# A change to a kernel

A Trainium2 kernel in Tile. Each change is traced through the code before it is run; then its result is given, and at the end why.

## The inputs

From the reference program:

~~~python
D_MODEL = 1024
BATCH = 1
SEQ = 1024
DEPTH = 2
HEAD_DIM = 64
M_HEADS = 4
M_DIM = 64
CONV_WIDTH = 4
CHUNK = 128
S_HEADS = 8
S_KV_HEADS = 2
WINDOW = 128
D_HEADS = 4
D_QK = 32
D_V = 64
Q_BLOCK = 128
ROPE_THETA = 10000.0
D_FF = 4 * D_MODEL
EPS = 1e-6
M_WIDTH = M_HEADS * M_DIM
S_WIDTH = S_HEADS * HEAD_DIM
S_KV_WIDTH = S_KV_HEADS * HEAD_DIM
D_QK_WIDTH = D_HEADS * 2 * D_QK
D_WIDTH = D_HEADS * D_V
MIX_WIDTH = M_WIDTH + S_WIDTH + D_WIDTH
SPLIT_SIZES = (M_WIDTH, M_WIDTH, M_WIDTH, M_WIDTH, M_HEADS, M_HEADS,
               S_WIDTH, S_KV_WIDTH, S_KV_WIDTH,
               D_QK_WIDTH, D_QK_WIDTH, D_WIDTH)
IN_WIDTH = sum(SPLIT_SIZES)
kernel_name = 'hybrid_mlstm_swa_diffattn_block'
_drawn_inputs = setup_inputs
def setup_inputs(seed: int = 0) -> dict:
    key = jax.random.key(seed)
    ks = jax.random.split(key, 21)
    f32 = jnp.float32
    def nrm(k, shape, scale):
        return jax.random.normal(k, shape, f32) * scale
    def gain(k, shape):
        return 1.0 + 0.02 * jax.random.normal(k, shape, f32)
    return {
        'x': jax.random.normal(ks[0], (BATCH, SEQ, D_MODEL), f32),
        'w_in': nrm(ks[1], (DEPTH, D_MODEL, IN_WIDTH), D_MODEL ** -0.5),
        'conv_w': nrm(ks[2], (DEPTH, CONV_WIDTH, 2 * M_WIDTH), CONV_WIDTH ** -0.5),
        'conv_b': nrm(ks[3], (DEPTH, 2 * M_WIDTH), 0.01),
        'i_bias': nrm(ks[4], (DEPTH, M_HEADS), 0.1),
        'f_bias': 3.0 + nrm(ks[5], (DEPTH, M_HEADS), 0.5),
        'm_norm_g': gain(ks[6], (DEPTH, M_WIDTH)),
        'sinks': nrm(ks[7], (DEPTH, S_HEADS), 0.5),
        'lam_q1': nrm(ks[8], (DEPTH, D_QK), 0.1),
        'lam_k1': nrm(ks[9], (DEPTH, D_QK), 0.1),
        'lam_q2': nrm(ks[10], (DEPTH, D_QK), 0.1),
        'lam_k2': nrm(ks[11], (DEPTH, D_QK), 0.1),
        'sub_g': gain(ks[12], (DEPTH, D_V)),
        'w_out': nrm(ks[13], (DEPTH, MIX_WIDTH, D_MODEL), MIX_WIDTH ** -0.5),
        'w_up': nrm(ks[14], (DEPTH, D_MODEL, D_FF), D_MODEL ** -0.5),
        'w_down': nrm(ks[15], (DEPTH, D_FF, D_MODEL), D_FF ** -0.5),
        'g_pre_mix': gain(ks[16], (DEPTH, D_MODEL)),
        'g_post_mix': gain(ks[17], (DEPTH, D_MODEL)),
        'g_pre_mlp': gain(ks[18], (DEPTH, D_MODEL)),
        'g_post_mlp': gain(ks[19], (DEPTH, D_MODEL)),
    }
def setup_inputs(seed=0):
    import zlib
    import numpy as np
    out = dict(_drawn_inputs(seed))
    spreads = {}
    factors = {'conv_b': 8.0,
     'i_bias': 64.0,
     'm_norm_g': 15.801,
     'sinks': 34.022,
     'sub_g': 13.056,
     'g_post_mix': 2.798,
     'g_pre_mlp': 3.265,
     'g_post_mlp': 3.481}
    for name, (base, spread) in spreads.items():
        noise = np.random.default_rng([zlib.crc32(name.encode()), seed]).standard_normal(out[name].shape)
        drawn = base * np.exp(spread * noise) if base else spread * noise
        out[name] = __import__('jax').numpy.asarray(drawn.astype(out[name].dtype))
    for name, factor in factors.items():
        out[name] = (out[name] * factor).astype(out[name].dtype)
    return out
~~~

## The kernel

This version passes the check below. Parts that the changes do not touch are left out, as marked.

~~~python
import math
from contextlib import ExitStack, nullcontext
import numpy as np
import concourse.bass as bass
import concourse.tile as tile
from concourse import mybir
from concourse._compat import with_exitstack
F32 = mybir.dt.float32
F32R = mybir.dt.float32r
BF16 = mybir.dt.bfloat16
AF = mybir.ActivationFunctionType
ALU = mybir.AluOpType
AX = mybir.AxisListType
P = 128
T = 1024
DM = 1024
DFF = 4096
DEPTH = 2
EPS = 1e-6
NEG = -1e30
POS = 1e30
NT = T // P
EARLY = 100000
PB_IB, PB_FB, PB_SINK, PB_MG, PB_SUBG, PB_LAM = 0, 4, 8, 16, 272, 336
PB_W = 464
@with_exitstack
def hybrid_kernel(ctx: ExitStack, tc: tile.TileContext, x_in, w_t, w_g, w_v, w_out, w_up, w_down,
                  pb, cv, gains, g_mlp, rope_t, masks, out):
    nc = tc.nc
    PSUM = bass.MemoryType.PSUM
    tc.cur_priority = 100000
    cst = ctx.enter_context(tc.tile_pool(name="cst", bufs=1))
    sm = ctx.enter_context(tc.tile_pool(name="sm", bufs=1))
    st = ctx.enter_context(tc.tile_pool(name="st", bufs=3))
    st8 = ctx.enter_context(tc.tile_pool(name="st8", bufs=5))
    pools = {}
    def pool(tag, bufs, space=None):
        kw = {} if space is None else {"space": space}
        pools[tag] = ctx.enter_context(tc.tile_pool(name="p_" + tag, bufs=bufs, **kw))
    pool("big", 6)
    pool("whl", 2)
    pool("wd", 4)
    pool("ws", 4)
    pool("e", 4)
    pool("at", 2)
    pool("pt", 2)
    pool("ev", 6)
    pool("raw", 2)
    pool("od", 3)
    pool("ys", 1)
    pool("mo", 1)
    pool("yy", 2)
    pool("mm", 2, PSUM)
    pool("ad", 2, PSUM)
    pool("as", 2, PSUM)
    pool("pvd", 1, PSUM)
    pool("pvs", 1, PSUM)
    dr = ctx.enter_context(tc.tile_pool(name="dr", bufs=2, space=bass.MemoryType.DRAM))
    nc.scalar.preload_act_table_set("natural_log_exp_and_others")
    def new(tag, shape, name, dt=F32):
        return pools[tag].tile(list(shape), dt, name=name, tag=tag)
    def BIG(name, dt=F32R):
        return new("big", (P, 4096), name, dt)
    def BIG3(name, dt=F32R):
        return BIG(name, dt).rearrange("p (t c) -> p t c", t=4)
    def EV(name, dt=F32, shape=(P, 512)):
        return new("ev", shape, name, dt)
    def PS(tag, name):
        return new(tag, (P, 512), name)
    def ahead(n):
        return tc.high_priority(offset=n) if n else nullcontext()
    def split(hi, lo, src):
        nc.scalar.copy(hi, src)
        nc.vector.tensor_sub(lo, src, hi.bitcast(F32))
    def load_split(hi, lo, src):
        raw = lo.bitcast(F32)
        nc.sync.dma_start(raw, src)
        nc.scalar.copy(hi, raw)
        nc.vector.tensor_sub(lo, raw, hi.bitcast(F32))
    def load_w(hi, lo, src, step, gain=None):
        for c in range(0, hi.shape[1], step):
            with ahead(1000):
                r = new("raw", (P, step), "rw")
                nc.sync.dma_start(r, src[:, c:c + step])
            with ahead(1000):
                if gain is None:
                    split(hi[:, c:c + step], lo[:, c:c + step], r)
                    continue
                for j in range(step // P):
                    cs, rj, g = slice(c + j * P, c + j * P + P), r[:, j * P:j * P + P], gain[:, c // P + j:c // P + j + 1]
                    nc.scalar.activation(hi[:, cs], rj, AF.Copy, scale=g)
                    nc.vector.scalar_tensor_tensor(out=lo[:, cs], in0=rj, scalar=g, in1=hi[:, cs].bitcast(F32),
                                                   op0=ALU.mult, op1=ALU.subtract)
    x_tiles = {}
    def load_x(t):
        with ahead(5000):
            x_tiles[t] = new("e", (P, DM), "xt")
            nc.sync.dma_start(x_tiles[t], x_in[t * P:(t + 1) * P, :])
    load_x(0)
    mk = cst.tile([P, 5 * P], F32, name="mk")
    with ahead(5000):
        nc.sync.dma_start(mk[:, 0:P], masks[:, 0:P])
    nc.sync.dma_start(mk[:, P:5 * P], masks[:, P:5 * P])
    ident = mk[:, 0:P]
    tri_u = mk[:, P:2 * P]
    sel_l = mk[:, 2 * P:3 * P]
    jj = mk[:, 3 * P:4 * P]
    m_st = mk[:, 4 * P:5 * P]
    mdif = cst.tile([P, 512], F32, name="mdif")
    nc.vector.memset(mdif[:, 0:384], 0.0)
    nc.sync.dma_start(mdif[:, 384:512], masks[:, 6 * P:7 * P])
    m_swa = cst.tile([P, 2 * P], F32, name="m_swa")
    nc.sync.dma_start(m_swa, masks[:, 5 * P:7 * P])
    m_cur = m_swa[:, P:2 * P]
    mhalf = cst.tile([P, 8], F32, name="mhalf")
    nc.vector.memset(mhalf, -0.5)
    def rstd_of(ss, n, eps=EPS):
        rs = st.tile([P, n], F32, name="rs", tag="rs")
        nc.gpsimd.tensor_scalar(rs, ss, eps, None, ALU.add)
        nc.gpsimd.tensor_tensor(out=rs, in0=rs, in1=mhalf[:, 0:n], op=ALU.pow)
        return rs
    def rstd_row(src):
        junk = EV("junk", BF16, (P, 1024))
        ss = st.tile([P, 1], F32, name="ss", tag="ss")
        nc.scalar.activation(junk, src, AF.Square, scale=1.0 / 32.0, accum_out=ss)
        return rstd_of(ss, 1)
    def pre_norm_transpose(src, g, h, hT, lT, t):
        rs = rstd_row(src)
        if g is None:
            nc.scalar.activation(h, src, AF.Copy, scale=rs)
        else:
            scale_gain(h, src, rs, g)
        transpose_split(h, hT, lT, t)
    def transpose_split(h, hT, lT, t):
        for b in range(2):
            tr = PS("as", "tr")
            for j in range(4):
                k = b * 4 + j
                nc.tensor.transpose(tr[:, j * P:(j + 1) * P], h[:, k * P:(k + 1) * P], ident)
            split(hT[:, t, b * 512:(b + 1) * 512], lT[:, t, b * 512:(b + 1) * 512], tr)
    def load_gain(dst, l, j):
        nc.scalar.dma_start(dst, gains[l, j:j + 1, :].partition_broadcast(P))
    def load_gain_halves(l, j):
        gs = []
        for hf in range(2):
            g = EV("gh")
            nc.scalar.dma_start(g, gains[l, j:j + 1, hf * 512:(hf + 1) * 512].partition_broadcast(P))
            gs.append(g)
        return gs
    def scale_gain(out, src, rs, g):
        if not isinstance(g, list):
            nc.vector.scalar_tensor_tensor(out=out, in0=src, scalar=rs, in1=g, op0=ALU.mult, op1=ALU.mult)
            return
        for hf in range(2):
            hs = slice(hf * 512, (hf + 1) * 512)
            nc.vector.scalar_tensor_tensor(out=out[:, hs], in0=src[:, hs], scalar=rs, in1=g[hf], op0=ALU.mult, op1=ALU.mult)
    hT = [BIG3(f"hT{i}") for i in range(2)]
    lT = [BIG3(f"lT{i}") for i in range(2)]
# ... lines 159 to 169 left out
    def first_norm(t):
        if t not in x_tiles:
            load_x(t)
        pre_norm_transpose(x_tiles[t], g0, x_tiles[t], hT[t // 4], lT[t // 4], t % 4)
    first_norm(0)
    x_cur = x_in
    for l in range(DEPTH):
        lam_init = 0.8 - 0.6 * math.exp(-0.3 * l)
        last_layer = l == DEPTH - 1
        pbt = sm.tile([P, PB_W], F32, name="pbt")
        nc.scalar.dma_start(pbt, pb[l:l + 1, :].partition_broadcast(P))
        cvt = sm.tile([P, 4, 5], F32, name="cvt")
        nc.scalar.dma_start(cvt, cv[l])
        lamp = EV("lamp", F32, (P, 2, 32))
        nc.vector.tensor_mul(lamp, pbt[:, PB_LAM:PB_LAM + 64].rearrange("p (a b) -> p a b", a=2),
                             pbt[:, PB_LAM + 64:PB_LAM + 128].rearrange("p (a b) -> p a b", a=2))
        lams = sm.tile([P, 2], F32, name="lams")
        nc.vector.tensor_reduce(out=lams, in_=lamp, axis=AX.X, op=ALU.add)
        lame = sm.tile([P, 2], F32, name="lame")
        nc.scalar.activation(lame, lams, AF.Exp)
        nlam = sm.tile([P, 1], F32, name="nlam")
        nc.vector.tensor_sub(nlam, lame[:, 1:2], lame[:, 0:1])
        nc.vector.tensor_scalar(nlam, nlam, -lam_init, None, ALU.add)
        nsk = sm.tile([P, 8], F32, name="nsk")
        nc.vector.tensor_scalar(nsk, pbt[:, PB_SINK:PB_SINK + 8], -1.0, None, ALU.mult)
        subg = pbt[:, PB_SUBG:PB_SUBG + 64]
        nc.vector.tensor_scalar(subg, subg, 1.0 - lam_init, 8.0, ALU.mult, ALU.mult)
        d_rope = [dr.tile([8, 16, 2, 2, T], F32, name=f"d_rope{i}") for i in range(2)]
        s_ropeq = dr.tile([8, 32, 2, 2, T], F32, name="s_ropeq")
        s_ropek = dr.tile([2, 32, 2, 2, T], F32, name="s_ropek")
        m_qk = dr.tile([NT, P, 4, P], F32, name="m_qk")
        m_v = dr.tile([T, 390], F32, name="m_v")
        m_g = dr.tile([T, 256], F32, name="m_g")
        m_rows = dr.tile([NT, 2, 4, P], F32, name="m_rows")
        mix_d = dr.tile([2, P, T], F32, name="mix_d")
        x_mid = dr.tile([T, DM], F32, name="x_mid")
        x_new = dr.tile([T, DM], F32, name="x_new") if not last_layer else out
        def proj_tiles(*groups):
            wts = []
            for idx, _, _, _, wtag in groups:
                for i in idx:
                    if wtag == "whl":
                        w = new("whl", (P, 2, 1024), "wt", F32R)
                        hi, lo = w[:, 0], w[:, 1]
                    else:
                        hi, lo = (new(wt_, (P, 1024), "wt", F32R) for wt_ in wtag)
                    load_w(hi, lo, w_t[l, i], 512)
                    wts.append((hi, lo))
            for half in range(2):
                wi = iter(wts)
                for idx, evac, tables, rtag, _ in groups:
                    if tables is not None:
                        with ahead(1000):
                            tab = new(rtag[1], (P, 2, 512), "tab")
                            nc.sync.dma_start(tab, rope_t[tables, :, :, half * 512:(half + 1) * 512])
                    qs = []
                    for i in idx:
                        hi, lo = next(wi)
                        q = PS("mm", "pt")
                        n = 0
                        for k in range(8):
                            kc = slice(k * P, (k + 1) * P)
                            for a, b in ((hi[:, kc], hT[half][:, :, kc]), (hi[:, kc], lT[half][:, :, kc]),
                                         (lo[:, kc], hT[half][:, :, kc])):
                                nc.tensor.matmul(q, lhsT=a, rhs=b, start=n == 0, stop=n == 23)
                                n += 1
                        qs.append(q)
                        if tables is None:
                            with ahead(1000):
                                evac(i, half, q)
                    if tables is not None:
                        with ahead(1000):
                            evac(half, qs, tab, rtag[0])
        def hi_lo(r, store):
            hi = r[:, 0].bitcast(F32R)
            nc.scalar.copy(hi, r[:, 1])
            store(0)
            nc.vector.tensor_sub(r[:, 1], r[:, 1], r[:, 0])
            store(1)
        def rope_pair(d, h0, nh, low_first=False):
            def f(half, qs, tab, tag):
                qa, qb = qs
                c, sn = tab[:, 0], tab[:, 1]
                hs = slice(half * 512, (half + 1) * 512)
                ra, rb = (new(tag, (P, 2, 512), "rot") for _ in range(2))
                t = EV("t")
                nc.vector.tensor_mul(ra[:, 1], qa, c)
                nc.vector.tensor_mul(rb[:, 1], qa, sn)
# ... lines 258 to 265 left out
        def rope_single(d):
            def f(half, qs, tab, tag):
                q, = qs
                c, sn = tab[:, 0], tab[:, 1]
                hs = slice(half * 512, (half + 1) * 512)
                r = new(tag, (P, 2, 512), "rot")
                t = EV("t")
                nc.vector.tensor_mul(r[:, 1], q, c)
                nc.vector.tensor_mul(t[0:64], q[64:128], sn[64:128])
# ... lines 275 to 277 left out
                def store(s_):
                    for x_ in range(2):
                        nc.sync.dma_start(d[:, :, x_, s_, hs].rearrange("h p n -> (h p) n"), r[x_ * 64:(x_ + 1) * 64, s_])
# ... lines 281 to 283 left out
        gi = sm.tile([P, 4, NT], F32, name="gi")
        gf = sm.tile([P, 4, NT], F32, name="gf")
# ... lines 286 to 289 left out
        def nat_mm(q, t, w_of, n):
            i = 0
            for k in range(8):
                lh = hT[t // 4][:, t % 4, k * P:(k + 1) * P]
                ll = lT[t // 4][:, t % 4, k * P:(k + 1) * P]
                wh, wl = w_of(k)
                for a, b in ((lh, wh), (lh, wl), (ll, wh)):
                    nc.tensor.matmul(q[:, 0:n], lhsT=a, rhs=b, start=i == 0, stop=i == 23)
                    i += 1
        def g2(t):
            q = PS("mm", "pg")
            nat_mm(q, t, lambda k: (wg[k][:, 0], wg[k][:, 1]), 392)
            with ahead(EARLY):
                nc.vector.tensor_add(gi[:, :, t], q[:, 0:4], pbt[:, PB_IB:PB_IB + 4])
                nc.vector.tensor_add(gf[:, :, t], q[:, 4:8], pbt[:, PB_FB:PB_FB + 4])
                qs_ = q[:, 8:136].rearrange("p (h c) -> p h c", h=2)
                vs = v6s[:, t].rearrange("p (h c) -> p h c", h=2)
                split(vs[:, :, 0:64], vs[:, :, 64:128], qs_)
                qd_ = q[:, 136:392].rearrange("p (h c) -> p h c", h=4)
                split(v6d[:, t, :, 0:64], v6d[:, t, :, 64:128], qd_)
        def sc32(name):
            return sm.tile([P, 32], F32, name=name)
        def v3(a):
            return a.rearrange("p (h c) -> p h c", h=4)
        em, ws, dec, u_g = sc32("em"), sc32("ws"), sc32("dec"), sc32("u_g")
        def gating():
            gif = gi.rearrange("p h c -> p (h c)")
            gff = gf.rearrange("p h c -> p (h c)")
            gt_ = EV("gtmp")
            free = iter(range(0, 512, 32))
            def tmp(n=1):
                o = next(free)
                for _ in range(n - 1):
                    next(free)
                return gt_[:, o:o + 32 * n]
# ... lines 325 to 336 left out
            nc.tensor.transpose(put[0:32, 0:P], u_g, ident)
            ut = EV("ut", F32, (32, P))
            nc.vector.tensor_copy(ut, put[0:32, 0:P])
            cmt = EV("cmt", F32, (32, P))
            nc.vector.tensor_tensor_scan(out=cmt, data0=ut, data1=ut, initial=-3e38, op0=ALU.max, op1=ALU.max)
            pcm = PS("as", "pcm")
# ... lines 343 to 354 left out
            mbig = tmp()
            nc.vector.tensor_max(v3(mbig), mprev, rep[:, 1])
            mx_g = tmp()
            nc.vector.tensor_max(v3(mx_g), mprev, v3(bcum[:, 1]))
            nmx = tmp()
            nc.vector.tensor_scalar(nmx, mx_g, -1.0, None, ALU.mult)
            amp = tmp()
            nc.vector.tensor_add(v3(amp), mprev, v3(nmx))
            nc.vector.tensor_add(em, bcum[:, 0], mx_g)
            nc.vector.tensor_scalar(em, em, -87.0, None, ALU.max)
            nc.scalar.activation(em, em, AF.Exp, scale=-1.0)
            nc.vector.tensor_sub(ws, u_g, mbig)
            nc.scalar.activation(ws, ws, AF.Exp)
            nc.vector.tensor_sub(v3(dec), mprev, v3(mbig))
            nc.scalar.activation(dec, dec, AF.Exp)
            prw = PS("as", "prw")
            nc.tensor.transpose(prw[0:32, 0:P], nmx, ident)
            nc.tensor.transpose(prw[0:32, P:2 * P], amp, ident)
            rows = EV("rows", F32, (32, 2, P))
            nc.vector.tensor_copy(rows.rearrange("p a c -> p (a c)"), prw[0:32, 0:2 * P])
            for a in range(2):
                for h in range(4):
                    nc.sync.dma_start(m_rows[:, a, h if a == 0 else (h % 2) * 2 + h // 2, :], rows[h * NT:(h + 1) * NT, a])
        dst = {}
        def diff_load(h, hf):
            ks = []
            if hf == 0:
                k_ = new("wd", (P, 2, 512), "ks", F32R)
                src = d_rope[1][2 * h:2 * h + 2, :, :, :, 0:512]
                nc.sync.dma_start(k_[0:32].bitcast(F32), src[:, :, :, 0].rearrange("m p x n -> (p x) m n"))
                nc.sync.dma_start(k_[32:96].bitcast(F32), src.rearrange("m p x s n -> (p x s) m n"))
                ks = [k_[:, m] for m in range(2)]
            else:
                for m in range(2):
                    k_ = new("wd", (P, T), "ks", F32R)
                    src = d_rope[1][2 * h + m]
                    nc.sync.dma_start(k_[0:32].bitcast(F32), src[:, :, 0].rearrange("p x n -> (p x) n"))
                    nc.sync.dma_start(k_[32:96].bitcast(F32), src.rearrange("p x s n -> (p x s) n"))
                    ks.append(k_)
            q_ = new("wd", (P, 2, 512), "qs", F32R)
            src = d_rope[0][2 * h:2 * h + 2, :, :, :, hf * 512:(hf + 1) * 512]
            nc.sync.dma_start(q_[0:32].bitcast(F32), src[:, :, :, 1].rearrange("m p x n -> (p x) m n"))
            nc.sync.dma_start(q_[32:96].bitcast(F32), src.rearrange("m p x s n -> (p x s) m n"))
            return ks, q_
        drd = {}
        def dtag(k, h, g):
            return "as" if h * 4 + g < 11 and k >= 2 else "ad"
        def diff1(h, g, opnd, i):
            ks, qs = opnd
            es = dst.setdefault((h, g), [])
            if i == 0:
                drd[h, g] = st8.tile([P, 2, 2], F32, name="rd", tag="rd")
            rd = drd[h, g][:, i]
            q = 2 * g + i
            L = (q + 1) * P
            nch = (L + 511) // 512
            den = st.tile([P, 2], F32, name="den", tag="den")
            emap = []
            for m in range(2):
                e = new("e", (P, T), "e")
                nb = st.tile([P, 2], F32, name="nb", tag="nb")
                for c in range(nch):
# ... lines 417 to 420 left out
                    nc.tensor.matmul(sp[:, 0:w], lhsT=qs[0:96, m, (q % 4) * P:(q % 4 + 1) * P],
                                     rhs=ks[m][0:96, c0:c0 + w], start=True, stop=True)
                    mask = mdif[:, 512 - n:512] if c == nch - 1 else mdif[:, 0:1].broadcast_to([P, 512])
                    nc.vector.tensor_tensor_reduce(out=e[:, c0:c0 + n], in0=sp[:, 0:n], in1=mask,
# ... lines 425 to 430 left out
            r1 = st.tile([P, 1], F32, name="r1", tag="r1")
# ... lines 432 to 436 left out
        def diff2(h, g):
            es = dst[h, g]
            pv = PS("pvd", "pv")
            for kp in range(g + 1):
# ... lines 441 to 449 left out
                at = new("at", (P, 2, 512), "at", F32R)
                split(at[:, 0], at[:, 1], tr)
                for j in range(2):
                    kb = 2 * kp + j
                    for s in range(2):
                        nc.tensor.matmul(pv[:, 0:256], lhsT=v6d[:, kb, h], rhs=at[:, s, j * 256:(j + 1) * 256],
                                         start=kb == 0 and s == 0, stop=kb == 2 * g + 1 and s == 1)
            ot = new("od", (P, 256), "ot")
            nc.scalar.copy(ot, pv[:, 0:256])
            dst[h, g] = ot
        def diff3(h, g):
            ot = dst[h, g]
            nat = PS(dtag(3, h, g), "nat")
            for i in range(2):
                nc.tensor.matmul(nat[:, i * P:(i + 1) * P], lhsT=ot[:, i * P:(i + 1) * P], rhs=jj, start=True, stop=True)
            ss = st.tile([P, 2], F32, name="ss2", tag="ss2")
            on = new("od", (P, 256), "on")
            for i in range(2):
                nc.scalar.activation(on[:, 128 + i * 64:192 + i * 64], nat[:, i * P:i * P + 64], AF.Square,
                                     scale=drd[h, g][:, i, 0:1], accum_out=ss[:, i:i + 1])
            rs = rstd_of(ss, 2, 64 * EPS)
            nc.gpsimd.tensor_mul(rs, rs, drd[h, g][:, :, 0])
            for i in range(2):
                nc.vector.scalar_tensor_tensor(out=on[:, i * 64:(i + 1) * 64], in0=nat[:, i * P:i * P + 64],
                                               scalar=rs[:, i:i + 1], in1=subg, op0=ALU.mult, op1=ALU.mult)
            dst[h, g] = on
        def diff4(h, g):
            on = dst[h, g]
            tb = PS(dtag(4, h, g), "tb")
            for i in range(2):
                nc.tensor.transpose(tb[0:64, i * P:(i + 1) * P], on[:, i * 64:(i + 1) * 64], ident)
            o = new("od", (P, 256), "oo")
            nc.scalar.copy(o[0:64], tb[0:64, 0:256])
            nc.sync.dma_start(mix_d[h // 2, (h % 2) * 64:(h % 2) * 64 + 64, g * 256:(g + 1) * 256], o[0:64])
        mxs = {}
        def mx_tile(grp, t):
            if (grp, t) not in mxs:
                mxs[grp, t] = new("e", (P, 2, 4, P), "mxl", F32R)
            return mxs[grp, t]
        sst = {}
        sop = {}
        ptn = [0]
        def swa_load(kv, hf):
            if hf == 0:
                kk = []
                for s_ in range(2):
                    k_ = new("ws", (P, T), "kk", F32R)
                    for j in range(2):
                        nc.sync.dma_start(k_[j::2].bitcast(F32), s_ropek[kv, :, :, s_].rearrange("p x n -> (p x) n"))
                    kk.append(k_)
                sop["k"] = kk
            qq = []
            for pr in range(2):
                w = new("ws", (P, 2, 512), "qq", F32R)
                h0 = kv * 4 + pr * 2
                nc.sync.dma_start(w.bitcast(F32), s_ropeq[h0:h0 + 2, :, :, :, hf * 512:(hf + 1) * 512]
                                  .rearrange("m p x s n -> (p x s) m n"))
                qq.append(w)
            sop["q"] = qq
        def swa1(kv, i):
# ... lines 510 to 512 left out
            nsink = nsk[:, kv * 4:kv * 4 + 4]
            k0 = max(i - 1, 0) * P
            n = P if i == 0 else 2 * P
            mask = m_cur if i == 0 else m_swa
            e = new("pt", (P, 4, 256), "es")
            sst[kv, i] = e
            nb = st.tile([P, 4], F32, name="nb4", tag="nb4")
            es_ = st.tile([P, 4], F32, name="es4", tag="es4")
            den = st.tile([P, 4], F32, name="den4", tag="den4")
            for pr in range(2):
                sp = PS("as", "ss")
                pp = slice(pr * 2, pr * 2 + 2)
                for m in range(2):
                    o = sp[:, m * 256:(m + 1) * 256]
                    for s in range(2):
                        nc.tensor.matmul(o, lhsT=qq[pr][:, m, (i % 4) * P:(i % 4 + 1) * P],
                                         rhs=kk[s][:, k0:k0 + 256], start=s == 0, stop=s == 1)
                for m in range(2):
                    hh = pr * 2 + m
# ... lines 532 to 538 left out
            nc.vector.tensor_sub(es_, nb, nsink)
            nc.scalar.activation(es_, es_, AF.Exp)
            nc.vector.tensor_add(den, den, es_)
            nc.vector.reciprocal(den, den)
            for hh in range(4):
                if hh == 0:
                    nc.scalar.activation(e[:, hh, 0:n], e[:, hh, 0:n], AF.Copy, scale=den[:, hh:hh + 1])
                else:
                    nc.vector.tensor_scalar(e[:, hh, 0:n], e[:, hh, 0:n], den[:, hh:hh + 1], None, ALU.mult)
        def swa2(kv, i):
            e = sst[kv, i]
            pv = PS("pvs", "pvs")
            nb_ = 1 if i == 0 else 2
            for j in range(nb_):
                kb = i if i == 0 else i - 1 + j
                tr = PS("as", "trs")
                for hh in range(4):
                    nc.tensor.transpose(tr[:, hh * P:(hh + 1) * P], e[:, hh, j * P:(j + 1) * P], ident)
                pt = sb_pt[ptn[0] % 2]
                ptn[0] += 1
                split(pt[:, 0], pt[:, 1], tr)
                for s in range(2):
                    nc.tensor.matmul(pv, lhsT=v6s[:, kb, kv * P:(kv + 1) * P], rhs=pt[:, s],
                                     start=j == 0 and s == 0, stop=j == nb_ - 1 and s == 1)
            y = new("ys", (64, 512), "ys")
            nc.scalar.copy(y, pv[64:128])
            y4 = y.rearrange("p (a b c) -> p a b c", a=2, b=2)
            p4 = pv.rearrange("p (a b c) -> p a b c", a=2, b=2)
            yy = new("yy", (P, 2, P), "yy")
            for b in range(2):
                nc.vector.tensor_add(yy[b * 64:(b + 1) * 64], y4[:, :, b, :], p4[0:64, :, b, :])
            mx = mx_tile(kv, i)
            k0 = 2 if kv == 0 else 0
            split(mx[:, 0, k0:k0 + 2], mx[:, 1, k0:k0 + 2], yy)
        zprev = {}
        def sigmoid(s, y):
            nc.vector.tensor_scalar(s, y, -44.0, None, ALU.max)
            nc.scalar.activation(s, s, AF.Exp, scale=-1.0)
            nc.scalar.activation(s, s, AF.Ln, bias=1.0)
            nc.scalar.activation(s, s, AF.Exp, scale=-1.0)
        def conv_evac(i, half, q):
            j = i - 9
            z = EV("z", F32, (P, 515))
            if half == 0:
                nc.gpsimd.memset(z[:, 0:3], 0.0)
            else:
                nc.scalar.copy(z[:, 0:3], zprev[j])
            nc.scalar.copy(z[:, 3:515], q)
            y = EV("yc")
            nc.scalar.activation(y, q, AF.Identity, scale=cvt[:, j, 3:4], bias=cvt[:, j, 4:5])
            if half == 0:
                zp = sm.tile([P, 3], F32, name=f"zp{j}")
                nc.scalar.copy(zp, z[:, 512:515])
                zprev[j] = zp
            for w in range(3):
                nc.vector.scalar_tensor_tensor(out=y, in0=z[:, w:w + 512], scalar=cvt[:, j, w:w + 1], in1=y,
                                               op0=ALU.mult, op1=ALU.add)
            s = EV("sg")
            sigmoid(s, y)
            if j >= 2:
# ... lines 599 to 603 left out
        def nat_group(idx, evac):
            wv = []
            for j in range(2):
                w = new("whl", (P, 2, 1024), "wv", F32R)
                load_w(w[:, 0], w[:, 1], w_v[l, idx, :, 1024 * j:1024 * j + 1024], 512)
                wv.append(w.rearrange("p s (k c) -> p s k c", k=4))
            for t in range(NT):
                q = PS("mm", "pn")
                nat_mm(q, t, lambda k: (wv[k // 4][:, 0, k % 4], wv[k // 4][:, 1, k % 4]), 256)
                with ahead(1000):
                    evac(t, q[:, 0:256])
        def mv_evac(t, q):
            y = EV("mv")[:, 0:390]
            y4 = y.rearrange("p (a b n) -> p a b n", a=2, b=3)
            nc.gpsimd.memset(y4[:, :, 1], 0.0)
            nc.gpsimd.memset(y4[:, :, 0:3:2, 64:65], 1.0)
            nc.scalar.copy(y4[:, :, 0:3:2, 0:64], q.rearrange("p (a b n) -> p a b n", a=2, b=2))
            nc.sync.dma_start(m_v[t * P:(t + 1) * P, :], y)
        def mo_evac(t, q):
            y = EV("mo")[:, 0:256]
            sigmoid(y, q)
            nc.vector.tensor_mul(y, y, pbt[:, PB_MG:PB_MG + 256])
            nc.sync.dma_start(m_g[t * P:(t + 1) * P, :], y)
        mst = {}
        def mlstm_init():
            b0 = BIG("mb0", F32)
            b1 = BIG("mb1", F32)
            mst["qk"] = [b0[:, j * 512:(j + 1) * 512].rearrange("p (j n) -> p j n", j=4) for j in range(2)]
            mst["qbd"] = [b0[:, 1024 + j * 512:1536 + j * 512].rearrange("p (a b n) -> p a b n", a=2, b=2) for j in range(2)]
            mst["rb"] = [b0[:, 2048 + j * 512:2560 + j * 512].rearrange("p (h n) -> p h n", h=4) for j in range(2)]
            mst["v1"] = [b0[:, 3072 + j * 390:3462 + j * 390].rearrange("p (a b n) -> p a b n", a=2, b=3) for j in range(2)]
            mst["ai"] = [b1[:, j * 256:(j + 1) * 256].rearrange("p (a n) -> p a n", a=2) for j in range(2)]
            mst["wk"] = [b1[:, 512 + j * 256:768 + j * 256].rearrange("p (h n) -> p h n", h=4) for j in range(2)]
            mst["sg"] = [b1[:, 1024 + j * 256:1280 + j * 256] for j in range(2)]
            mst["hm"] = [b1[:, 1536 + j * 512:2048 + j * 512].rearrange("p (s h n) -> p s h n", s=2, h=4) for j in range(2)]
            mst["out"] = new("mo", (P, 2, T), "mo")
            mst["stt"] = b1[:, 3072:3332].rearrange("p (a b n) -> p a b n", a=2, b=2)
            nc.gpsimd.memset(mst["stt"], 0.0)
            for j in range(2):
                for b in range(2):
                    nc.gpsimd.memset(mst["qbd"][j][(1 - b) * 64:(2 - b) * 64, :, b, :], 0.0)
        def mlstm1(c):
            cc = slice(c * P, (c + 1) * P)
            qk, qbd, rb, v1, ai, sg = (mst[n][c % 2] for n in ("qk", "qbd", "rb", "v1", "ai", "sg"))
            nc.sync.dma_start(qk, m_qk[c])
            for b in range(2):
# ... lines 650 to 666 left out
            if c < NT - 1:
                kn = PS("ad", "kn")
                for p_ in range(2):
                    nc.tensor.transpose(kn[:, p_ * P:(p_ + 1) * P], qk[:, 2 + p_], ident)
                nc.vector.tensor_mul(mst["wk"][c % 2], kn[:, 0:256].rearrange("p (h n) -> p h n", h=4),
                                     v3(ws)[:, :, c:c + 1].broadcast_to([P, 4, 64]))
        def mlstm2(c):
            rb, v1, ai, wk, hm, sg = (mst[n][c % 2] for n in ("rb", "v1", "ai", "wk", "hm", "sg"))
            stt = mst["stt"]
            nat = PS("pvd", "natm")
            for p_ in range(2):
# ... lines 678 to 684 left out
            if c < NT - 1:
# ... lines 686 to 690 left out
                for p_ in range(2):
                    for b in range(2):
                        rr = slice(b * 64, b * 64 + 64)
                        nc.vector.scalar_tensor_tensor(out=stt[rr, p_, b], in0=stt[rr, p_, b],
                                                       scalar=v3(dec)[rr, p_ * 2 + b, c:c + 1],
# ... lines 696 to 698 left out
            dn = st.tile([P, 4], F32, name="dn", tag="dn")
# ... lines 700 to 702 left out
            ss = st.tile([P, 4], F32, name="ss4", tag="ss4")
            nc.vector.tensor_mul(hm[:, 0], natv[:, :, 0:64], dn.unsqueeze(2).broadcast_to([P, 4, 64]))
            nc.scalar.activation(hm[:, 1], hm[:, 0], AF.Square, scale=0.125)
            nc.vector.tensor_reduce(out=ss, in_=hm[:, 1], axis=AX.X, op=ALU.add)
            rs = rstd_of(ss, 4)
            nc.vector.tensor_mul(hm[:, 0], hm[:, 0], rs.unsqueeze(2).broadcast_to([P, 4, 64]))
            nc.vector.tensor_mul(hm[:, 0], hm[:, 0], sg.rearrange("p (h n) -> p h n", h=4))
        def mlstm3(c):
            hm = mst["hm"][c % 2]
            tb = PS("ad", "tbm")
            for p_ in range(2):
                nc.tensor.transpose(tb[:, p_ * P:(p_ + 1) * P],
                                    hm[:, 0, 2 * p_:2 * p_ + 2].rearrange("p h n -> p (h n)"), ident)
            nc.scalar.copy(mst["out"][:, :, c * P:(c + 1) * P], tb[:, 0:256].rearrange("p (k n) -> p k n", k=2))
        mix_kt = (6, 7, 2, 3, 4, 5, 0, 1)
        def out_group(k0, slots, first, fin):
            wo = []
            nk = 4
            for k in range(nk):
                if slots[k] == "whl":
                    w = new("whl", (P, 2, DM), "wo", F32R)
                    hi, lo = w[:, 0], w[:, 1]
                else:
                    hi = new(slots[k], (P, DM), "woh", F32R)
                    lo = new(slots[k], (P, DM), "wol", F32R)
                kt = mix_kt[k0 + k]
                load_w(hi, lo, w_out[l, kt * P:(kt + 1) * P, :], 512)
                wo.append((hi, lo))
            for t in range(NT):
                ts = slice(t * P, (t + 1) * P)
                mx = mxs[k0 // 4, t]
                with ahead(EARLY):
                    if k0 == 0:
                        load_split(mx[:, 0, 0:2], mx[:, 1, 0:2], mix_d[:, :, ts].rearrange("k p n -> p k n"))
                    else:
                        split(mx[:, 0, 2:4], mx[:, 1, 2:4], mst["out"][:, :, ts])
                for n in range(2):
                    q = PS("mm", "po")
                    i = 0
                    for k in range(nk):
                        for a, b in ((0, 0), (0, 1), (1, 0)):
                            mm = nc.tensor.matmul(q, lhsT=mx[:, a, k], rhs=wo[k][b][:, n * 512:(n + 1) * 512],
                                                  start=i == 0, stop=i == 3 * nk - 1)
                            i += 1
                    if fin is not None and n == 0 and t >= 2:
                        with ahead(1000), tc.issue_after(mm.ins):
                            fin[1](t - 2)
                    a = acc[t // 4][:, t % 4, n * 512:(n + 1) * 512]
                    with ahead(EARLY):
                        if first:
                            nc.scalar.copy(a, q)
                        else:
                            nc.vector.tensor_add(a, a, q)
                if fin is not None:
                    with ahead(1000):
                        fin[0](t)
            if fin is not None:
                with ahead(1000):
                    for t in range(NT - 2, NT):
                        fin[1](t)
        def sdest(i):
            return (s_ropek, 0) if i == 8 else (s_ropeq, (i - 4) * P)
# ... lines 765 to 782 left out
        def e_swa():
            ssteps = [(kv, i) for kv in range(2) for i in range(NT)]
            for i in range(len(ssteps) + 1):
                if i < len(ssteps):
                    swa1(*ssteps[i])
                if i >= 1:
                    swa2(*ssteps[i - 1])
                yield
        def e_mlstm():
            mlstm_init()
            for c in range(NT + 2):
                if c < NT:
                    mlstm1(c)
                if 1 <= c <= NT:
                    mlstm2(c - 1)
                if c >= 2:
                    mlstm3(c - 2)
                yield
        def run(*gens):
            def pri(g, n):
                it = iter(g)
                while True:
                    with ahead(n):
                        try:
                            next(it)
                        except StopIteration:
                            return
                    yield
            lists = [(pri(g, early), n) for g, n, early in gens]
            done = [0] * len(lists)
            while any(d < n for d, (_, n) in zip(done, lists)):
                j = min((j for j in range(len(lists)) if done[j] < lists[j][1]), key=lambda j: (done[j] + 1) / lists[j][1])
                next(lists[j][0], None)
                done[j] += 1
            for g, _ in lists:
# ... lines 818 to 820 left out
        def get_acc():
            acc.extend(BIG3(f"acc{i}", F32) for i in range(2))
        def p_d():
            proj_tiles(((0, 1), rope_pair(d_rope[0], 0, 8, True), 0, ("e", "at"), "whl"),
                       ((2, 3), rope_pair(d_rope[1], 0, 8), 1, ("e", "at"), ("wd", "ws")))
        def p_g2():
            for k in range(8):
# ... lines 828 to 833 left out
                if l == 0:
                    split(w[:, 0], w[:, 1], wg0[k // 2][:, k % 2])
                else:
                    load_w(w[:, 0], w[:, 1], w_g[l, :, k, :], 392)
                wg.append(w)
            for t in range(NT):
# ... lines 840 to 843 left out
        def p_s():
            proj_tiles(((8,), rope_single(s_ropek), 3, ("ws", "pt"), "whl"))
            proj_tiles(((4, 5), rope_pair(s_ropeq, 0, 4), 2, ("ws", "pt"), "whl"))
            proj_tiles(((6, 7), rope_pair(s_ropeq, 4, 4), 2, ("ws", "pt"), "whl"))
        def p_m():
            proj_tiles(((9, 10), conv_evac, None, None, "whl"))
            proj_tiles(((11, 12), conv_evac, None, None, "whl"))
        def p_g1():
            nat_group(0, mv_evac)
            nat_group(1, mo_evac)
# ... lines 854 to 863 left out
        get_acc()
        out_group(0, ("whl", "whl", "wd", "wd"), True, None)
        g_post = new("at", (P, DM), "g_post")
        load_gain(g_post, l, 1)
        gk = sm.tile([P, 8], F32, name="gk")
# ... lines 869 to 872 left out
        def post_mix(t):
            a = acc[t // 4][:, t % 4, :]
            xt = new("pt", (P, DM), "xt2")
            nc.sync.dma_start(xt, x_src[t * P:(t + 1) * P, :])
            ag = new("at", (P, DM), "ag")
            nc.vector.tensor_mul(ag, a, g_post)
            rs = rstd_row(a)
            nc.vector.scalar_tensor_tensor(out=xt, in0=ag, scalar=rs, in1=xt, op0=ALU.mult, op1=ALU.add)
            nc.sync.dma_start(x_mid[t * P:(t + 1) * P, :], xt)
            rs = rstd_row(xt)
            nc.scalar.activation(a, xt, AF.Copy, scale=rs)
        def post_mix_tr(t):
            transpose_split(acc[t // 4][:, t % 4, :], h2[t // 4], h2[2 + t // 4], t % 4)
# ... lines 886 to 890 left out
        def up(w, us, half):
            q = PS("mm", "pu")
            n = 0
            for k in range(8):
                kc = slice(k * P, (k + 1) * P)
                for a, b in ((0, 0), (0, 2), (1, 0)):
                    nc.tensor.matmul(q, lhsT=w[:, a, kc], rhs=h2[b + half][:, :, kc], start=n == 0, stop=n == 23)
                    n += 1
            r = EV("r")
            nc.scalar.activation(r, q, AF.Relu)
            hs = slice(half * 512, (half + 1) * 512)
            nc.scalar.activation(us[0][:, hs], r, AF.Square)
            nc.vector.tensor_mul(r, r, r)
# ... lines 904 to 907 left out
        for c in range(len(ffs)):
            final = c == len(ffs) - 1
            nf = len(ffs[c])
            U = []
            W = []
            for f in range(nf):
                w = new("whl", (P, 2, 1024), "wu", F32R)
                load_w(w[:, 0], w[:, 1], w_up[l, ffs[c][f]], 512, gk)
                W.append(w)
                U.append([new(utag[f * 2 + s], (P, T), "u", F32R) for s in range(2)])
# ... lines 918 to 922 left out
            D = []
            for f in range(nf):
                r0 = ffs[c][f] * P
                hi = new("wd", (P, DM), "wdh", F32R)
                lo = new("ws", (P, DM), "wdl", F32R)
                load_w(hi, lo, w_down[l, r0:r0 + P, :], 512)
                D.append((hi, lo))
            if final:
                gt = [load_gain_halves(l, 2)]
# ... lines 932 to 937 left out
            def down_mm(q, t, n, f, i):
                for a, b in ((0, 0), (0, 1), (1, 0)):
                    nc.tensor.matmul(q, lhsT=U[f][a][:, t * P:(t + 1) * P], rhs=D[f][b][:, n * 512:(n + 1) * 512],
                                     start=i == 0, stop=i == 3 * nf - 1)
                    i += 1
                return i
            def down_evac(q, t, n):
                a = acc2[t // 4][:, t % 4, n * 512:(n + 1) * 512]
                with ahead(EARLY if final else 0):
                    if c == 0:
                        nc.scalar.copy(a, q)
                    else:
                        nc.vector.tensor_add(a, a, q)
                if final and n == 1:
                    with ahead(EARLY):
                        post_mlp(t)
            def post_mlp(t):
# ... lines 955 to 957 left out
                if last_layer:
                    ag = ag2[:, t % 2]
                    for hf in range(2):
                        hs = slice(hf * 512, (hf + 1) * 512)
                        nc.vector.tensor_mul(ag[:, hs], a[:, hs], gt[0][hf])
                    rs = rstd_row(a)
                    for hf in range(2):
                        hs = slice(hf * 512, (hf + 1) * 512)
                        nc.vector.scalar_tensor_tensor(out=ag[:, hs], in0=ag[:, hs], scalar=rs, in1=xt[:, hs], op0=ALU.mult, op1=ALU.add)
                        nc.sync.dma_start(x_new[t * P:(t + 1) * P, hs], ag[:, hs])
# ... lines 968 to 991 left out
def _rope_tables():
    pos = np.arange(T, dtype=np.float32)
    out = np.empty((4, P, 2, T), np.float32)
    for w, d in ((0, 32), (2, 64)):
        half = d // 2
        inv = np.power(10000.0, (-np.arange(half, dtype=np.float32) * np.float32(2.0) / np.float32(d)).astype(np.float64))
        inv = inv.astype(np.float32)
        ang = (inv[np.arange(P) % half][:, None] * pos[None, :]).astype(np.float64)
        for j, v in enumerate((np.cos(ang), np.sin(ang))):
            out[w, :, j, :] = (-(d ** -0.5) * v).astype(np.float32)
            out[w + 1, :, j, :] = v.astype(np.float32)
    return out
def _masks():
    r = np.arange(P)[:, None]
    c = np.arange(P)[None, :]
    m = np.zeros((P, 7, P), np.float32)
    m[:, 0] = r == c
    m[:, 1] = r <= c
    m[127, 2] = 1.0
    m[:, 3] = (c < 64) & ((r % 64) == c)
    m[:, 4] = np.where(r <= c, 0.0, NEG)
    m[:, 5] = np.where(c > r, 0.0, POS)
    m[:, 6] = np.where(c <= r, 0.0, POS)
    return m.reshape(P, 7 * P)
def _layout(inp):
# ... lines 1017 to 1023 left out
    def halves(cols, d):
        c = cols.reshape(-1, 2, d // 2)
        return [c[:, 0].reshape(-1), c[:, 1].reshape(-1)]
# ... lines 1027 to 1035 left out
    a["w_v"] = w_in[:, :, vcols].reshape(DEPTH, 8, P, 2, 256).transpose(0, 3, 2, 1, 4).reshape(DEPTH, 2, P, 2048)
    a["w_out"] = f["w_out"]
    a["w_up"] = f["w_up"].reshape(DEPTH, 8, P, 32, P).transpose(0, 3, 2, 1, 4).reshape(DEPTH, 32, P, 1024)
    a["w_down"] = f["w_down"]
# ... lines 1040 to 1049 left out
_INS = ["x", "w_t", "w_g", "w_v", "w_out", "w_up", "w_down", "pb", "cv", "gains", "g_mlp", "rope", "masks"]
def kernel(**inputs):
# ... lines 1052 to 1056 left out
    for name in _INS:
        a = lay[name]
        arrays[f"in_{name}_dram"] = a
        args.append(nc.dram_tensor(f"in_{name}_dram", a.shape, mybir.dt.from_np(a.dtype), kind="ExternalInput").ap())
    args.append(nc.dram_tensor("out_0_dram", (T, DM), F32, kind="ExternalOutput").ap())
# ... lines 1062 to 1066 left out
~~~

## The check

Each version is built for the chip and then run in the instruction-level simulator with its race detector on. The run must end, and the outputs must be finite and agree with the reference within bounds. A version can fail by a data race, a semaphore race, a deadlock, NaN or inf, wrong values, a read of memory that it has not written, or a refusal by the build. The simulator fills memory that was never written with NaN and refuses most reads of bytes that still belong to an earlier tile. Tile gives a tile its slot at its first write; tiles of one tag take their slots in the order in which the code first writes them, while other ready work may be reordered; a deadlock over slots is found when the kernel is built. The race detector takes semaphore waits and drains, with what follows from them, as order. Queue order serves between TensorE's matmuls and transposes, except in the row-tile case below; on another engine it does not order a compute instruction's write after an earlier compute instruction's read, whatever the distance. It also counts as data races, when nothing orders them, two engines on one PSUM bank and 32-partition quadrant, reads included; two matmuls from different row tiles of one tiling mode into one bank and quadrant; and two Pool instructions in which different Q7 cores both read or both write the same 16 partitions, the cores being counted from each operand's start partition. A wait on an engine's compute instruction covers its earlier compute instructions. Most reads of SBUF or PSUM bytes last written under another tensor's name are refused, padding included.

## Change 1, to the kernel above

~~~diff
--- before.py
+++ after.py
@@ -47,9 +47,8 @@
     pool("ev", 6)
     pool("raw", 2)
     pool("od", 3)
-    pool("ys", 1)
     pool("mo", 1)
-    pool("yy", 2)
+    pool("do", 1)
     pool("mm", 2, PSUM)
     pool("ad", 2, PSUM)
     pool("as", 2, PSUM)
@@ -72,15 +71,10 @@
     def split(hi, lo, src):
         nc.scalar.copy(hi, src)
         nc.vector.tensor_sub(lo, src, hi.bitcast(F32))
-    def load_split(hi, lo, src):
-        raw = lo.bitcast(F32)
-        nc.sync.dma_start(raw, src)
-        nc.scalar.copy(hi, raw)
-        nc.vector.tensor_sub(lo, raw, hi.bitcast(F32))
-    def load_w(hi, lo, src, step, gain=None):
+    def load_w(hi, lo, src, step, gain=None, stage="raw"):
         for c in range(0, hi.shape[1], step):
             with ahead(1000):
-                r = new("raw", (P, step), "rw")
+                r = new(stage, (P, step), "rw")
                 nc.sync.dma_start(r, src[:, c:c + step])
             with ahead(1000):
                 if gain is None:
@@ -201,7 +195,6 @@
         m_v = dr.tile([T, 390], F32, name="m_v")
         m_g = dr.tile([T, 256], F32, name="m_g")
         m_rows = dr.tile([NT, 2, 4, P], F32, name="m_rows")
-        mix_d = dr.tile([2, P, T], F32, name="mix_d")
         x_mid = dr.tile([T, DM], F32, name="x_mid")
         x_new = dr.tile([T, DM], F32, name="x_new") if not last_layer else out
         def proj_tiles(*groups):
@@ -376,6 +369,7 @@
                 for h in range(4):
                     nc.sync.dma_start(m_rows[:, a, h if a == 0 else (h % 2) * 2 + h // 2, :], rows[h * NT:(h + 1) * NT, a])
         dst = {}
+        d_out = new("do", (P, 2, T), "do")
         def diff_load(h, hf):
             ks = []
             if hf == 0:
@@ -478,9 +472,7 @@
             tb = PS(dtag(4, h, g), "tb")
             for i in range(2):
                 nc.tensor.transpose(tb[0:64, i * P:(i + 1) * P], on[:, i * 64:(i + 1) * 64], ident)
-            o = new("od", (P, 256), "oo")
-            nc.scalar.copy(o[0:64], tb[0:64, 0:256])
-            nc.sync.dma_start(mix_d[h // 2, (h % 2) * 64:(h % 2) * 64 + 64, g * 256:(g + 1) * 256], o[0:64])
+            nc.scalar.copy(d_out[(h % 2) * 64:(h % 2) * 64 + 64, h // 2, g * 256:(g + 1) * 256], tb[0:64, 0:256])
         mxs = {}
         def mx_tile(grp, t):
             if (grp, t) not in mxs:
@@ -560,11 +552,11 @@
                 for s in range(2):
                     nc.tensor.matmul(pv, lhsT=v6s[:, kb, kv * P:(kv + 1) * P], rhs=pt[:, s],
                                      start=j == 0 and s == 0, stop=j == nb_ - 1 and s == 1)
-            y = new("ys", (64, 512), "ys")
+            y = EV("ys", F32, (64, 512))
             nc.scalar.copy(y, pv[64:128])
             y4 = y.rearrange("p (a b c) -> p a b c", a=2, b=2)
             p4 = pv.rearrange("p (a b c) -> p a b c", a=2, b=2)
-            yy = new("yy", (P, 2, P), "yy")
+            yy = EV("yy", F32, (P, 2, P))
             for b in range(2):
                 nc.vector.tensor_add(yy[b * 64:(b + 1) * 64], y4[:, :, b, :], p4[0:64, :, b, :])
             mx = mx_tile(kv, i)
@@ -726,16 +718,14 @@
                     hi = new(slots[k], (P, DM), "woh", F32R)
                     lo = new(slots[k], (P, DM), "wol", F32R)
                 kt = mix_kt[k0 + k]
-                load_w(hi, lo, w_out[l, kt * P:(kt + 1) * P, :], 512)
+                load_w(hi, lo, w_out[l, kt * P:(kt + 1) * P, :], 512, stage="ev")
                 wo.append((hi, lo))
             for t in range(NT):
                 ts = slice(t * P, (t + 1) * P)
                 mx = mxs[k0 // 4, t]
                 with ahead(EARLY):
-                    if k0 == 0:
-                        load_split(mx[:, 0, 0:2], mx[:, 1, 0:2], mix_d[:, :, ts].rearrange("k p n -> p k n"))
-                    else:
-                        split(mx[:, 0, 2:4], mx[:, 1, 2:4], mst["out"][:, :, ts])
+                    ks, src = (slice(0, 2), d_out) if k0 == 0 else (slice(2, 4), mst["out"])
+                    split(mx[:, 0, ks], mx[:, 1, ks], src[:, :, ts])
                 for n in range(2):
                     q = PS("mm", "po")
                     i = 0
~~~

### Trace

1. The hunks in order:
   - Pools: `ys` (1) and `yy` (2) go, and `do` (1) comes.
   - `load_split` is removed, and `load_w` gains `stage="raw"`, passed to `new(stage, (P, step), "rw")`.
   - The DRAM tile `mix_d` is removed.
   - `d_out = new("do", (P, 2, T), "do")` is added per layer, after `gating`.
   - `diff4`: tile `oo` (tag `od`) and its DMA go. A ScalarE copy writes PSUM `tb[0:64, 0:256]` into a slice of `d_out`.
   - `swa2`: `y` and `yy` move to tag `ev`.
   - `out_group`: weights stage through `ev`, and the mix operand is split from `d_out` or `mst["out"]`.

2. Space, bytes per partition. Removed: `ys` 2048, `yy` 2 x 1024, so 4096. Added: `do` 2 x 1024 x 4 = 8192. Net growth is 4096. The visible pools afterwards:
   - big 98304
   - whl, wd, ws and e, 16384 each: 65536
   - at and pt: 16384
   - ev: 6 x 2080 (z is 2060, padded) = 12480
   - raw 4096, od 3072, mo 8192, do 8192

   These make 216256. `cst` shows 2560 + 2048 + 1024 + 32 = 5664. `sm` shows pbt 1856, cvt 96, four small tiles 128, gi and gf 256, four sc32 512, four zp 128 and gk 32, so 3008. `st` has 11 tags x 3 x 32 = 1056, and `st8` 160. The visible sum is 226144.

3. Does that exceed the limit? The old visible sum is 222048, already above about 208 KiB. The passing version was built, so the DMA scratch must be smaller than 16 KiB; where that is set lies in the left-out part of `kernel`. Against the 224 KiB = 229376 of active SBUF that the Trainium skill's SBUF page gives, 3232 bytes remain. Unseen tiles and the real scratch size prevent an exact total. The printed lines show no overflow, but the margin is thin.

4. `v6d` (8 x 4 x 128 words) and the `v6s` and `sb_pt` storage are not declared in the printed text. `v6d` at 16384 bytes equals one `big` slot, which is already counted. The change does not resize any of these.

5. Diff output layout. For h=0, g=0 the copy goes to partitions 0:64, plane 0, columns 0:256. For h=1, g=2: partitions 64:128, plane 0, columns 512:768. For h=3, g=3: partitions 64:128, plane 1, columns 768:1024. The old DMA target was `mix_d[h // 2, (h % 2) * 64:..., g * 256:...]`, so plane, row and column agree. Four h by four g covers 128 x 2 x 1024 with no gap. `e_diff` is unseen, but the old code also needed all sixteen blocks in `mix_d`, so its calls already supply them.

6. Is the copy legal for odd h? Input is PSUM partitions 0:64, output SBUF 64:128, on ScalarE, fp32. `nc.scalar.copy(y, pv[64:128])` in this passing kernel moves 64 rows between the same two starts in the opposite direction. Both operands hold 64 partitions starting at 0 or 64, and `tb` is read by the engine that read it before. The PSUM bank gets no new reader.

7. Reading side. For k0 == 0, `ks` is 0:2 and `src[:, :, ts]` is (P, 2, 128); `mx[:, 0, 0:2]` has that shape. `mix_kt[0:2]` is 6, 7, rows 768 to 1023 of w_out, the four diff heads, two per plane. Swa with kv=0 writes `k0 = 2`, planes 2:4, which are disjoint. For the other group `ks` is 2:4 and `src` is `mst["out"]`, exactly the old call. The conditional expression evaluates only the chosen pair, so a missing `mst["out"]` cannot be touched for k0 == 0.

8. Arithmetic: hi is the F32R copy of the source and lo is source minus hi. `load_split` computed the same from raw held in lo. Values are unchanged. The DVE subtract has two SBUF inputs, both starting at partition 0, so the different-quadrant hang cannot arise there.

9. Waits that left with the DMAs: the store waited for the ScalarE copy, the load for the stores. Now the `split` copy on ScalarE and the DVE `tensor_sub` both read `d_out` tile bytes, which Tile tracks as read after write. `ahead(EARLY)` alters priority only, not those edges. The subtract also follows hi, which ScalarE writes after `d_out`.

10. Does one slot for `do` deadlock across layers? Layer 1 first writes at its first `diff4`. The slot is freed by the layer 0 splits in `out_group(0, ...)`, t = 0 to 7. They precede it in program order and need nothing from layer 1. The WAR wait comes with the slot release, so there is no cycle.

11. `swa2` on `ev`: `y` (64,512) is 2048 bytes, `yy` 1024, both below 2060. First trip: y written from `pv[64:128]`, then `yy` rows 0:64 and 64:128 written by the two adds, then the split reads all 128 rows. No stale row is read. At most two of these live together inside one step.

12. Can `ev` order lock up? Tiles get slots in code order, so a cycle needs six tiles kept by code-later readers. These printed users (`t`; z, yc and sg; mv or mo; gtmp, ut, cmt and rows) finish within their own function call. `swa1` to `swa2` carries only `pt`. The `run` generators print no `ev` tile crossing a yield. At a middle step such as (0,4), y and yy thus take two of six slots.

13. Staging in `out_group`: 4 k x 2 chunks is eight `rw` tiles of 2048 bytes on `ev`. Each is read by one ScalarE copy and one DVE subtract. They may wait for hi's slot in whl, wd or ws, but that slot is held only by code-earlier matmul operands, whose own `ev` needs were served earlier. With `fin`, `junk` from `rstd_row` comes after all eight. `gh` halves are allocated in the final MLP chunk and come later still.

14. `od` loses `oo`: only `ot` and `on` rotate over three slots, so pressure drops. No printed line still names `load_split`, `mix_d`, `"ys"` as a pool or `"yy"`.

15. Weighing. No certain fault emerged. The riskiest new access is the split's read of `d_out[:, :, ts]`, closed by the sixteen ScalarE copies that fill the tile under that same name. The residual risk is a build refusal for space, with 4096 bytes added and about 3 KiB visible beneath the active size; next is an unseen long-lived `ev` tile. The forecast is a pass.

Verdict before the run: it passes the check (chance of passing: 82 in 100).

### Result

The version deadlocked.

~~~text
DeadlockException: Deadlock detected!
Tile gk_16222 (needed by I-16223, InstDMACopy from kernel.py::859) is waiting for a slot of tag 'gk' (without tag= or offset=, a tile's tag is its name) of pool 'sm' (bufs=1); all of that tag's slots are held by gk_5470.
Tile rw_6050 (needed by I-6051, InstDMACopy from kernel.py::78) is waiting for a slot of tag 'raw' of pool 'p_raw' (bufs=2); all of that tag's slots are held by rw_6027, rw_6037.
Tile mxl_4269 (needed by I-5348, InstTensorCopy from kernel.py::72) is waiting for a slot of tag 'e' of pool 'p_e' (bufs=4); all of that tag's slots are held by mxl_3927, mxl_3986, mxl_4093, mxl_4156.
Tile nsk_11079 (needed by I-11080, InstTensorScalarPtr from kernel.py::188) is waiting for a slot of tag 'nsk' (without tag= or offset=, a tile's tag is its name) of pool 'sm' (bufs=1); all of that tag's slots are held by nsk_183.
Tile yy_4724 (needed by I-4725, InstTensorTensor from kernel.py::561) is waiting for a slot of tag 'ev' of pool 'p_ev' (bufs=6); all of that tag's slots are held by ys_4722, yy_4266, yy_4379, yy_4438, yy_4561, yy_4611.
Tile pvs_4816 (needed by I-4824, InstMatmult from kernel.py::553) is waiting for a slot of tag 'pvs' (without tag= or offset=, a tile's tag is its name) of pool 'p_pvs' (bufs=1); all of that tag's slots are held by pvs_4703.
Tile ss_4960 (needed by I-4961, InstMatmult from kernel.py::520) is waiting for a slot of tag 'as' of pool 'p_as' (bufs=2); all of that tag's slots are held by trs_4880, trs_4889.
If the tiles on a line above must be live at the same time, raise bufs= for their tag or give some of them another tag.
  line 1052, in kernel: with tile.TileContext(nc) as tc:
~~~

## Trying a fix

All four `e` slots hold `mxl` tiles, and mxl_4269 waits for one. `yy_4266` to `yy_4611` cannot be released: their `split` writes go into `mxl` tiles without slots. With ys_4722 they fill all six `ev` slots, so yy_4724 waits. An `mxl` slot returns only after `out_group(0, ...)` multiplies from it. Those matmuls need weights, but `stage="ev"` makes their `rw` tiles queue in code order behind the remaining `swa2` tiles. This closes the cycle; the other lines likely follow from it. Previously staging used `raw`, independent of the stalled `yy` tiles. A repair can keep the weights that free `e` outside `ev`. Restoring `ys` and `yy` pools costs 4096 bytes, and the visible sum 226144 becomes 230240, above 229376. Staging through `raw` costs none and covers both `out_group` calls.

~~~diff
--- before.py
+++ after.py
@@ -719,5 +719,5 @@
                     lo = new(slots[k], (P, DM), "wol", F32R)
                 kt = mix_kt[k0 + k]
-                load_w(hi, lo, w_out[l, kt * P:(kt + 1) * P, :], 512, stage="ev")
+                load_w(hi, lo, w_out[l, kt * P:(kt + 1) * P, :], 512)
                 wo.append((hi, lo))
             for t in range(NT):
~~~

The output weights load through `raw` while `swa2` is stalled, so `out_group(0, ...)` can release its first `mxl` tiles and the `yy` tiles can drain. For `kv` = 1 only four `yy` tiles can wait on `e`, which fits six `ev` slots. Space is unchanged at 226144 visible bytes. The remaining risk is `junk` queued behind the last `yy`, or an `ev` user in left-out lines; no printed matmul that frees `e` needs `junk`, so a pass is likely. Chance of passing: 82 in 100.

The patched version passed the check.

The pass confirms that staging `w_out` through `raw` breaks the cycle, with `y` and `yy` still on `ev`; nothing was run on a chip. The patch cures the fault and gives up the staging through `ev`: six shared slots become two. Two points rest on left-out lines: that `swa2` precedes `out_group` in code order, and "both `out_group` calls", of which one is printed. Whether restored pools would fit was not tested. `stage` now has no printed user.

## Why change 1 failed

Tiles of one tag get their slots in the order in which the code first writes them. A tag therefore must not carry both tiles that wait for later code and, first written after them, a tile which that later code needs in order to run, unless the waiting tiles can be first written without that later code and the tag's slots are enough for all the waiting tiles and the later one together. The first half is Tile's slot order; the second applies here because `mx = mxs[k0 // 4, t]` is read by the `out_group` matmuls, whose weights were staged through `ev`.

Before the change, separate pools protected these lines. A stalled `yy` held one of its own two slots, and the weights came through `raw`.

On a chip. The build stops while the instructions are being ordered, so no program exists and nothing reaches a chip.

The trace in hindsight. Step 12 went wrong with "a cycle needs six tiles kept by code-later readers". The readers of `yy` are in `swa2` itself, and they are held up because the slots that they write into are freed only by later code. Its count, "At a middle step such as (0,4), y and yy thus take two of six slots", bounds nothing over several steps. It counted tiles within one call and assumed that each `yy` is released there. It never asked when the split into `mx`, which reads `yy`, can get its slot. `pool("e", 4)` and eight `mx_tile(0, i)` tiles, held until `out_group`, show that (0,4) is exactly the first blocked step. Counting on, (0,4) to (0,7) and (1,0) leave five `yy` on `ev`, and the next `ys` makes six.

Step 11's "At most two of these live together inside one step" holds for the tiles of one step, but it does not bound those of several steps. Step 13 asked only whether the `rw` tiles could be released once they had slots, not whether they could get `ev` slots behind the blocked `yy` tiles. Step 15 ranked a space refusal first, but the build stopped on slots, and the patched version passed with the same space. Step 10 examined only `do` for a cycle.

To carry over. When a tile moves into a shared tag, check whether its reader writes a tile whose slot is freed only by later code, and whether that later code now allocates from the same shared tag. Count the blocked tiles across iterations, not within one call.
